# A change to a kernel

A Trainium2 kernel in raw Bass. Each change is traced through the code before it is run; then its result is given, and at the end why.

## The inputs

From the reference program:

~~~python
D_MODEL = 2048
BATCH = 1
SEQ = 256
DEPTH = 1
N_HEADS = 16
HEAD_DIM = 128
ATTN_WIDTH = N_HEADS * HEAD_DIM
MOBA_BLOCK = 256
MOBA_TOPK = 3
Q_CHUNK = 64
CONV_WIDTH = 1024
CONV_KERNEL = 31
D_FF = 5632
LN_EPS = 1e-5
DN_ALPHA = (2 * DEPTH) ** 0.25
DN_BETA = (8 * DEPTH) ** -0.25
IN_SPLITS = [ATTN_WIDTH, ATTN_WIDTH, ATTN_WIDTH, 2 * CONV_WIDTH, D_MODEL, D_MODEL]
IN_COLS = sum(IN_SPLITS)
kernel_name = "moba_conformer_gated_hybrid_deepnorm"
_drawn_inputs = setup_inputs
def setup_inputs(seed: int = 0) -> dict:
    key = jax.random.key(seed)
    ks = jax.random.split(key, 24)
    f32 = jnp.float32
    nrm = lambda k, shape, s: jax.random.normal(k, shape, f32) * s
    gain = lambda k, n: 1.0 + nrm(k, (DEPTH, n), 0.02)
    bias = lambda k, n: nrm(k, (DEPTH, n), 0.02)
    return {
        "x": jax.random.normal(ks[0], (BATCH, SEQ, D_MODEL), f32),
        "ln1_g": gain(ks[1], D_MODEL), "ln1_b": bias(ks[2], D_MODEL),
        "ffn1_wg": nrm(ks[3], (DEPTH, D_MODEL, D_FF), D_MODEL ** -0.5),
        "ffn1_wu": nrm(ks[4], (DEPTH, D_MODEL, D_FF), D_MODEL ** -0.5),
        "ffn1_wd": nrm(ks[5], (DEPTH, D_FF, D_MODEL), DN_BETA * D_FF ** -0.5),
        "w_in": nrm(ks[6], (DEPTH, D_MODEL, IN_COLS), D_MODEL ** -0.5),
        "conv_dw": nrm(ks[7], (DEPTH, CONV_KERNEL, 1, CONV_WIDTH), CONV_KERNEL ** -0.5),
        "conv_db": bias(ks[8], CONV_WIDTH),
        "conv_ln_g": gain(ks[9], CONV_WIDTH), "conv_ln_b": bias(ks[10], CONV_WIDTH),
        "w_conv_out": nrm(ks[11], (DEPTH, CONV_WIDTH, D_MODEL), DN_BETA * CONV_WIDTH ** -0.5),
        "w_attn_out": nrm(ks[12], (DEPTH, ATTN_WIDTH, D_MODEL), DN_BETA * ATTN_WIDTH ** -0.5),
        "w_out": nrm(ks[13], (DEPTH, D_MODEL, D_MODEL), DN_BETA * D_MODEL ** -0.5),
        "ln2_g": gain(ks[14], D_MODEL), "ln2_b": bias(ks[15], D_MODEL),
        "ffn2_wg": nrm(ks[16], (DEPTH, D_MODEL, D_FF), D_MODEL ** -0.5),
        "ffn2_wu": nrm(ks[17], (DEPTH, D_MODEL, D_FF), D_MODEL ** -0.5),
        "ffn2_wd": nrm(ks[18], (DEPTH, D_FF, D_MODEL), DN_BETA * D_FF ** -0.5),
        "ln3_g": gain(ks[19], D_MODEL), "ln3_b": bias(ks[20], D_MODEL),
    }
def setup_inputs(seed=0):
    import zlib
    import numpy as np
    out = dict(_drawn_inputs(seed))
    spreads = {}
    factors = {'ln1_g': 2.681,
     'ln1_b': 2.69,
     'conv_db': 8.0,
     'conv_ln_g': 160.699,
     'conv_ln_b': 168.867,
     'ln2_g': 2.757,
     'ln2_b': 2.718,
     'ln3_g': 24.644,
     'ln3_b': 24.365}
    for name, (base, spread) in spreads.items():
        noise = np.random.default_rng([zlib.crc32(name.encode()), seed]).standard_normal(out[name].shape)
        drawn = base * np.exp(spread * noise) if base else spread * noise
        out[name] = __import__('jax').numpy.asarray(drawn.astype(out[name].dtype))
    for name, factor in factors.items():
        out[name] = (out[name] * factor).astype(out[name].dtype)
    return out
~~~

## The kernel

This version passes the check below. Parts that the changes do not touch are left out, as marked.

~~~python
from contextlib import ExitStack
import numpy as np
import concourse.bass as bass
from concourse import mybir
F32 = mybir.dt.float32
F32R = mybir.dt.float32r
ACT = mybir.ActivationFunctionType
ALU = mybir.AluOpType
AX_X = mybir.AxisListType.X
P = 128
D = 2048
T = 256
TT = T // P
FF = 5632
H = 16
DH = 128
# ... lines 17 to 22 left out
COLS = 512
UK = 2
# ... lines 25 to 31 stand in the diff
KF = FF // P
UF = KF // UK
KC = CC // P
UC = KC // UK
NFF = FF // COLS
ND = D // COLS
BLK = COLS // P
HG = 4
NG = H // HG
NORM_ORDER = ((0, 0), (0, 1), (1, 0), (1, 1), (0, 2), (0, 3), (1, 2), (1, 3))
SC = 3 * P
STEP = 32
QD = P // STEP
GK = 4
# ... lines 46 to 50 left out
A11, A21, A12, A22, S1, S2, S3, S4 = range(8)
BX, BY, BZ, BW = range(4)
# ... lines 53 to 78 stand in the diff
        self.at, self.first, self.load_at, self.row_no, self.sum_no, self.tail = {}, {}, {}, {}, {}, []
        self.order, self.freed, self.begin, self.rows_end = [], [], [], []
        n = rows = sums = 0
        for f in range(2):
# ... lines 83 to 85 left out
                self.load_at[f, 0, g] = len(self.order)
                self.load(f, "gu"[g // PIECES], 0, g % PIECES, n + g)
# ... lines 88 to 97 stand in the diff
                    else:
                        j, c = rows_of(b)[name]
                        self.load(f, "d", c, j, self.at[f, b, last])
# ... lines 101 to 114 left out
    def load(self, f, matrix, chunk, piece, last):
        self.order.append((f, matrix, chunk, piece))
        self.freed.append(last)
    def slots(self):
        where, wait, count, seen = [], [], [], [0] * SLOTS
# ... lines 120 to 126 stand in the diff
                count.append(seen[x])
                free[x] = self.freed[k]
# ... lines 129 to 150 left out
        earlier = sum(self.raw(k) == s for k in range(j))
# ... lines 152 to 163 left out
    conv_in = Segment(None, 4 * UD, 4, 1)
# ... lines 165 to 171 left out
def build(nc, stream, groups, xT, x, ln, conv_ln, conv_w, conv_b, consts, out):
    conv_in, first_q, heads, gates, attn_out, conv_out, mix_out = segments()
    G = Groups()
# ... lines 175 to 178 left out
    with ctx:
# ... lines 180 to 194 left out
        res = place("res", [P, TT, D])
# ... lines 196 to 200 left out
        at = [x_at]
# ... lines 202 to 205 left out
        xF_hi = ffn("xF_hi", [P, 8, 2 * GK, P], F32R)
# ... lines 207 to 210 left out
        hT_hi = ffn("hT_hi", [P, 2 * BLK, T], F32R)
        hT_lo = ffn("hT_lo", [P, 2 * BLK, T], F32R)
# ... lines 213 to 216 left out
        c_sb = ffn("c_sb", [P, TT, COLS])
# ... lines 218 to 220 left out
        act_sb = place("act_sb", [P, TT, COLS])
        h_in = place("h_in", [P, TT, QD, BLK, STEP], at=act_at)
        ident = place("ident", [P, P])
        stats = place("stats", [P, TT, ND, 6])
        mv = place("mv", [P, TT, 2])
# ... lines 226 to 234 left out
        ln_gb = {0: place("ln1_gb", [P, 2, D], at=more_at)}
        ln_gb[2] = ln_gb[0]
        at = [hid_at]
# ... lines 238 to 255 left out
        ln_gb[1] = place("ln2_gb", [P, 2, D], at=x_at + 4 * S1 * 2 * GK * P)
# ... lines 257 to 260 left out
        acc = ctx.enter_context(nc.psum_tensor("acc", [P, 4, COLS], F32))
        tb = ctx.enter_context(nc.psum_tensor("tb", [P, 4, COLS], F32))
        def sem(name):
            return ctx.enter_context(nc.semaphore(name))
# ... lines 265 to 280 left out
        g_used = sem("g_used")
# ... lines 282 to 286 left out
        emptied = sem("emptied")
# ... lines 288 to 292 left out
        gated_ffn = sem("gated_ffn")
        upped = sem("upped")
        multiplied = sem("multiplied")
        squared = sem("squared")
# ... lines 297 to 303 stand in the diff
        ident_loaded = sem("ident_loaded")
        gb_loaded = sem("gb_loaded")
# ... lines 306 to 310 left out
        var_ready = sem("var_ready")
        rstd_ready = sem("rstd_ready")
# ... lines 313 to 334 left out
        b_ln1 = 0
# ... lines 336 to 350 left out
        def wait_lo(engine, n):
            if n < HALVES:
                engine.wait_ge(half_lo, 2 * (n + 1))
            else:
# ... lines 355 to 366 stand in the diff
            n = ((A11, A12), (A21, A22))[t][p // 2]
            blocks = slice(GK * (p % 2), GK * (p % 2 + 1))
            return xF_hi[:, n, blocks], xF_lo[:, n, blocks]
        def source(f, b, name):
            return g_raw[slot_of[G.load_at[f, b, name]]]
        def row_banks(b, name):
# ... lines 373 to 380 stand in the diff
        bank_sets = (acc, tb)
        def f32(ap):
            return ap.bitcast(F32)
# ... lines 384 to 475 left out
        def _(act):
# ... lines 477 to 520 left out
            def g_split(n, source):
                if n >= RING:
                    act.wait_ge(g_used, n - RING + 1)
                if N1 <= n < N1 + RING:
                    act.wait_ge(unit_used, max(u for u in range(mix_out.unit(ND - 1, UD)) if (u + SPLIT0) % SPLIT // 2 == n % RING) + 1)
                act.activation(g_hi[:, n % RING], source[:], ACT.Copy).then_inc(g_hi_ready, 1)
            def loaded(k):
                act.wait_ge(g_loaded[slot_of[k]], 16 * loads_before(k))
            def silu(f, b):
                act.wait_ge(g_used, after_up(f, b))
                if ups(f, b):
                    act.wait_ge(h_lo, TT * ups(f, b))
                for t in range(TT):
# ... lines 534 to 540 stand in the diff
                    act.wait_ge(s_made, 4 * f + n + 1)
                    act.activation(xF_hi[:, s_n], raw_F[:, s_n], ACT.Copy).then_inc(x_hi, 1)
# ... lines 543 to 551 left out
            def split_loaded(f, b, name, load):
                loaded(G.load_at[f, b, load])
                split(f, b, name, load)
            def split_sum(f, b, name, load, total):
                act.wait_ge(t_ready, G.sum_no[f, b, total])
                split(f, b, name, load)
            def seed(f, b, name):
                j, c = rows_of(b)[name]
                if name == "D1" or (name == "D4" and b == 1):
                    if b > 1:
                        act.wait_ge(upped, TT * ((NFF - 1) * f + b - 1))
                    else:
                        act.wait_ge(multiplied, TT * ups(f, 0) + TT)
# ... lines 565 to 571 stand in the diff
                    act.wait_ge(ln_ready, 18)
                for t, bank in enumerate(row_banks(b, name)):
                    act.activation(bank, res[:, t, c * COLS:(c + 1) * COLS], ACT.Copy,
                                   scale=1.0 if j else ALPHA).then_inc(seeded, 1)
            def empty(f, b, name):
                j, c = rows_of(b)[name]
                act.wait_ge(g_used, G.at[f, b, name] + 1)
                for t, bank in enumerate(row_banks(b, name)):
                    act.activation(res[:, t, c * COLS:(c + 1) * COLS], bank, ACT.Copy).then_inc(emptied, 1)
            def fork(f, b, dst, src, behind):
# ... lines 582 to 588 stand in the diff
                X, Y, Z, W = (tb[:, bank] for bank in (BX, BY, BZ, BW))
                split_loaded(f, b, "P1", "qa")
                split_sum(f, b, "P5", "qa", "T1")
# ... lines 592 to 611 left out
            def full_block(f, b):
                X, Y, Z, W = (bank_sets[b % 2][:, bank] for bank in (BX, BY, BZ, BW))
# ... lines 614 to 643 left out
                split_loaded(f, b, "P2a", "ga")
                split_loaded(f, b, "P2b", "gb")
                seed(f, b, "D4")
# ... lines 647 to 693 stand in the diff
            for q, blocks in enumerate((slice(0, 2), slice(2, 4), slice(4, 8))):
                act.wait_ge(x_loaded[q], 16)
                act.activation(xF_hi[:, A11:A21 + 1, blocks], x_stage[:, blocks].rearrange("p k (t n) -> p t k n", t=TT),
                               ACT.Copy).then_inc(x_hi, 1)
                for h in ((0,), (1,), (2, 3))[q]:
                    two = slice(2 * (h % 2), 2 * (h % 2) + 2)
                    act.wait_ge(half_loaded[h], 16)
                    act.activation(g_hi[:, h // 2, two], g_raw[slot_of[h // 2]][:, two], ACT.Copy).then_inc(half_hi, 1)
            for p in (2, 3):
                act.wait_ge(x_loaded[p + 1], 16)
                for t in range(TT):
                    act.activation(piece(p, t)[0], x_stage[:, GK * p:GK * (p + 1), t * P:(t + 1) * P],
                                   ACT.Copy).then_inc(x_hi, 1)
# ... lines 707 to 718 left out
            def conv_ahead(n):
                hi(conv_in, 0, *((0, 1, 2, 3), (4,), (5,), (6,), (7,))[n])
# ... lines 721 to 826 left out
        def _(dve):
            steps = [0]
            pieces_done = [0]
            def lo(seg, i, *units):
                for j in units:
                    dve.wait_ge(hi_ready, seg.unit(i, j) + 1)
                    s = seg.split(j)
                    dve.tensor_tensor(w_lo[:, s], raw[:, seg.raw(j)], f32(w_hi[:, s]),
                                      ALU.subtract).then_inc(lo_ready, 1)
# ... lines 836 to 840 left out
            def block_lo(dst, hi_part, bank, done):
                dve.wait_ge(lhs_hi, done)
                dve.tensor_tensor(dst, tb[:, bank].rearrange("p (b n) -> p b n", b=BLK), f32(hi_part),
                                  ALU.subtract).then_inc(lhs_lo, 1)
# ... lines 845 to 856 left out
            def lo_group(f, b, name, load):
                g_lo_of(G.at[f, b, name], source(f, b, load))
# ... lines 859 to 878 left out
            def up_rows(f, b, t):
                bank, n = ((BZ, 2), (BW, 3))[t]
                behind = ("P3b", "P5b")[t] if is_full(b) else ("P3", "u3")[t]
                dve.wait_ge(forked, forks(f, b, n))
                dve.wait_ge(g_used, G.at[f, b, behind] + 1)
                dve.tensor_tensor(c_sb[:, t], bank_sets[b % 2][:, bank], c_sb[:, t], ALU.subtract).then_inc(upped, 1)
            def hidden_lo(f, b):
                for t in range(TT):
                    dve.wait_ge(h_hi, TT * ups(f, b) + t + 1)
                    dve.tensor_tensor(by_step(hT_lo, b, t), h_in[:, t], f32(by_step(hT_hi, b, t)),
                                      ALU.subtract).then_inc(h_lo, 1)
            def half_sums_before(f, b):
                qa, ra, ua = (source(f, b, name) for name in ("qa", "ra", "ua"))
                load_done(f, b, "ra")
                split_done(f, b, "P1")
                add(qa, qa, ra)
                load_done(f, b, "ua")
                dve.wait_ge(t_ready, G.sum_no[f, b, "T1"])
                add(ra, ra, ua)
            def second_half_sum(f, b):
                qa = source(f, b, "qa")
                split_done(f, b, "P5")
                add(qa, qa, source(f, b, "ua"))
            def fourth_half_sum(f, b):
                qa = source(f, b, "qa")
                split_done(f, b, "P6")
                load_done(f, b, "ga")
                add(qa, qa, source(f, b, "ga"))
# ... lines 907 to 928 left out
            def full_block(f, b):
                qa, qb, ra, ua, ub, gb = (source(f, b, name) for name in ("qa", "qb", "ra", "ua", "ub", "gb"))
# ... lines 931 to 960 left out
                lo_group(f, b, "P2a", "ga")
                up_rows(f, b, 0)
                lo_group(f, b, "P2b", "gb")
# ... lines 964 to 1014 stand in the diff
                    x11, x21 = (x_stage[:, 0:2 * GK, t * P:(t + 1) * P] for t in range(TT))
                    x12, x22 = (x_stage[:, 2 * GK:4 * GK, t * P:(t + 1) * P] for t in range(TT))
# ... lines 1017 to 1027 left out
            def factor_lo(f, n):
                s_n = (S1, S3, S2, S4)[n]
                dve.wait_ge(x_hi, 7 + 4 * f + n + 1)
                dve.tensor_tensor(xF_lo[:, s_n], raw_F[:, s_n], f32(xF_hi[:, s_n]), ALU.subtract).then_inc(x_lo, 1)
# ... lines 1032 to 1038 left out
                        else:
                            factor_lo(f, m)
# ... lines 1041 to 1049 stand in the diff
                dve.scalar_tensor_tensor(out=res[:, t, cols], in0=res[:, t, cols], scalar=ALPHA, in1=acc[:, t],
                                         op0=ALU.mult, op1=ALU.add).then_inc(acc_out[0], 1)
            def row_stats(t, c, cols, use):
                dve.wait_ge(acc_out[0], 2 * use + t + 1)
                return dve.bn_stats(stats[:, t, c], res[:, t, cols])
            def finish_stats(t, last, groups):
                dve.wait_ge(ln_step, step(last))
# ... lines 1057 to 1063 stand in the diff
                pieces_done[0] += len(pieces)
# ... lines 1065 to 1071 stand in the diff
                    dve.wait_ge(ln_step, mark)
                    dve.scalar_tensor_tensor(out=res[:, t, cols], in0=act_sb[:, p % 2], scalar=rstd[:, t],
                                             in1=gb[:, 1, cols], op0=ALU.mult, op1=ALU.add).then_inc(ln_ready, 1)
            last_cols = slice((ND - 1) * COLS, D)
            def norm(n, b0, ahead, last_rows, dst):
                gb = ln_gb[n]
                def piece_lo(m):
                    t, p = NORM_ORDER[m]
                    hi_part, lo_part = dst(p, t)
# ... lines 1081 to 1091 stand in the diff
                dve.wait_ge(rstd_ready, rs[0] + 2)
                norm_pieces(1, (0, 1), gb)
# ... lines 1094 to 1103 left out
                ahead(4)
                norm_pieces(1, (3,), gb)
# ... lines 1106 to 1122 stand in the diff
                return row_stats(t, ND - 1, last_cols, use)
            rs = [0]
            def rows_before(seg, i, u0, ahead, between):
                cols = bass.ds(COLS * (i - 1), COLS)
# ... lines 1127 to 1134 left out
            for q, blocks in enumerate((slice(0, 2), slice(2, 4), slice(4, 8))):
                dve.wait_ge(x_hi, q + 1)
                dve.tensor_tensor(xF_lo[:, A11:A21 + 1, blocks], x_stage[:, blocks].rearrange("p k (t n) -> p t k n", t=TT),
                                  f32(xF_hi[:, A11:A21 + 1, blocks]), ALU.subtract).then_inc(x_lo, 1)
                for h in ((0,), (1,), (2, 3))[q]:
                    two = slice(2 * (h % 2), 2 * (h % 2) + 2)
                    dve.wait_ge(half_hi, h + 1)
                    dve.tensor_tensor(g_lo[:, h // 2, two], g_raw[slot_of[h // 2]][:, two],
                                      f32(g_hi[:, h // 2, two]), ALU.subtract).then_inc(half_lo, 1)
            for p in (2, 3):
                for t in range(TT):
                    dve.wait_ge(x_hi, 3 + 2 * (p - 2) + t + 1)
                    dve.tensor_tensor(piece(p, t)[1], x_stage[:, GK * p:GK * (p + 1), t * P:(t + 1) * P],
# ... lines 1148 to 1159 stand in the diff
                    tile_full(conv_in, 0, c, last, t)
                    dve.tensor_tensor(act_sb[:, t], act_sb[:, t], acc[:, 2 + t], ALU.mult).then_inc(acc_out[1], 1)
# ... lines 1162 to 1289 left out
            with dve.Fori(1, ND) as i:
                rows_before(mix_out, i, u0_mix, lambda: lo(mix_out, i, 0, 1, 2, 3), lambda: None)
# ... lines 1292 to 1323 stand in the diff
            def add_from_hbm(f, b, onto, name, ready):
                k = G.load_at[f, b, name]
# ... lines 1326 to 1332 stand in the diff
                    hidden_out(f, b)
                    hidden_in(f, b)
# ... lines 1335 to 1341 left out
            for n in range(4 * TT):
                if n == 3 * TT:
                    round_trips(1)
                pool.wait_ge(var_ready, n + 1)
# ... lines 1346 to 1348 left out
        def _(pe):
            def product(out_ap, x, k, rows, s, b, begin, end):
                cols = slice(b * COLS, (b + 1) * COLS)
# ... lines 1352 to 1379 left out
            def rows_out(seg, u0, x, behind_last, tail):
                g = groups_of(seg.n)
                with pe.Fori(1, ND) as i:
                    chunk(seg, i - 1, 0, seg.n, 0, x, i + (u0 - 1), groups=g[-tail:])
                    chunk(seg, i, 0, seg.n, 0, x, i + u0, groups=g[:-tail])
                chunk(seg, ND - 1, 0, seg.n, 0, x, u0 + ND - 1, groups=[range(g[-tail][0], seg.n)], after=behind_last)
# ... lines 1386 to 1400 left out
            def product_group(f, b, name, bank, factor, half=0, begin=False):
                n = G.at[f, b, name]
                wait_lo(pe, n)
                for blk in range(GK):
                    mm = mm3(bank, xF_hi[:, factor, GK * half + blk], xF_lo[:, factor, GK * half + blk], n, blk,
                             begin and blk == 0, blk == GK - 1)
                mm.then_inc(g_used, 1)
            def plain_group(f, b, name, banks, p, second=None):
                n = G.at[f, b, name]
                wait_lo(pe, n)
                for t in range(TT):
                    if t and second:
                        second()
                    for blk in range(GK):
                        mm = mm3(banks[t], piece(p, t)[0][:, blk], piece(p, t)[1][:, blk], n, blk, False, blk == GK - 1)
                mm.then_inc(g_used, 1)
            def plain_half(f, use, ready, after):
                n = G.first[f, 0] + PIECES * use
                banks = (acc[:, BZ], acc[:, BW]) if use else (acc[:, 0], acc[:, 1])
                for pair in ((0, 1), (2, 3)):
                    for t in range(TT):
                        if f and use == 0 and pair[0] == 0:
                            pe.wait_ge(acc_out[0], TT * (u0_mix + ND - 1) + t + 1)
                        for p in pair:
                            if t == 0 and not (f == 0 and use == 0 and p < HALVES):
                                wait_lo(pe, n + p)
                            for half in range(2):
# ... lines 1428 to 1431 left out
                                for blk in (2 * half, 2 * half + 1):
                                    mm = mm3(banks[t], piece(p, t)[0][:, blk], piece(p, t)[1][:, blk], n + p, blk,
                                             p == 0 and blk == 0, p == PIECES - 1 and blk == GK - 1)
                                if t == 1 and half == 1:
                                    mm.then_inc(g_used, 1)
                                if (2 * p + half, t) in after:
                                    after[(2 * p + half, t)]()
            def wait_fork(f, b, n):
                pe.wait_ge(forked, forks(f, b, n))
            def wait_empty(f, b, name):
                pe.wait_ge(emptied, TT * (G.row_no[f, b, name] + 1))
            def down_tile(n, bank, j, t, begin, end, after={}):
                for blk in range(GK):
                    cols = slice(t * P, (t + 1) * P)
# ... lines 1446 to 1453 stand in the diff
                n, (j, c) = G.at[f, b, name], rows_of(b)[name]
                wait_lo(pe, n)
                pe.wait_ge(h_lo, TT * ups(f, j) + TT)
                for t, bank in enumerate(row_banks(b, name)):
                    pe.wait_ge(seeded, TT * G.row_no[f, b, name] + t + 1)
                    mm = down_tile(n, bank, j, t, False, True)
                mm.then_inc(g_used, 1)
            def first_block(f):
                b = 1
                X, Y, Z, W = (tb[:, bank] for bank in (BX, BY, BZ, BW))
# ... lines 1464 to 1479 left out
            def full_block(f, b):
                X, Y, Z, W = (bank_sets[b % 2][:, bank] for bank in (BX, BY, BZ, BW))
# ... lines 1482 to 1500 left out
                product_group(f, b, "P4a", X, A22, 0)
                product_group(f, b, "P2a", Y, A12, 0)
# ... lines 1503 to 1555 stand in the diff
            def ffn(f, ready, after, behind):
                plain_half(f, 0, ready, after)
                if f:
                    pe.wait_ge(acc_out[1], 2 * u1_end)
                plain_half(f, 1, {}, {})
                pe.wait_ge(x_lo, 11 + 4 * f)
# ... lines 1562 to 1570 stand in the diff
                pe.wait_ge(ln_ready, r0 + n + 1)
                if b0 or n >= 4:
# ... lines 1573 to 1585 left out
            def first_turn():
                pe.wait_ge(ident_loaded, 16)
# ... lines 1588 to 1591 left out
            def turn_conv(n):
                for t in range(TT):
                    pe.wait_ge(acc_out[1], 2 * n + t + 1)
                    if n == 1:
# ... lines 1596 to 1601 stand in the diff
            chunk(conv_in, 0, 3 * UD, UD, 1, xT, 1)
            chunk(first_q, 0, 0, UD, 0, xT, u0_q, after={(3, 0): lambda: turn_conv(1)})
            pe.wait_ge(ch_ready, 4)
            with pe.Fori(0, NG) as g:
# ... lines 1606 to 1624 left out
                def outputs():
                    pe.wait_ge(pT_ready, HG * g + HG)
                    for h in range(HG):
                        o = tb[:, h // 2, (h % 2) * T:(h % 2 + 1) * T]
                        cols = slice(h * DH, (h + 1) * DH)
                        pe.matmul(o, vt[:, 0, cols], pT[:, h, 0:T], start=True, stop=False)
                        mm = pe.matmul(o[:, P:T], vt[:, 1, cols], pT[:, h, T:SC], start=False, stop=True)
# ... lines 1632 to 1725 left out
~~~

## The check

Each version is built for the chip and then run in the instruction-level simulator with its race detector on. The run must end, and the outputs must be finite and agree with the reference within bounds. A version can fail by a data race, a semaphore race, a deadlock, NaN or inf, wrong values, a read of memory that it has not written, or a refusal by the build. The simulator fills memory that was never written with NaN and refuses most reads of bytes that still belong to an earlier tile.

## Change 1, to the kernel above

~~~diff
--- before.py
+++ after.py
@@ -25,7 +25,7 @@
 UNIT = UK * COLS
 RAW = 4
 SPLIT = 8
-SPLIT0 = 4
+SPLIT0 = 2
 GROUP = 4
 KD = D // P
 UD = KD // UK
@@ -53,26 +53,25 @@
 FULL = ("P1a", "P1b", "D1", "D2", "P5a", "P5b", "P6a", "P3a", "P6b", "P3b", "P7a", "P7b", "D3", "P4a", "P2a", "P2b",
         "D4", "P4b")
 FIRST = ("P1", "P5", "P2", "u1", "P6", "u3", "P7", "P3", "g1", "D3", "P4", "g3", "D4")
-LAST = ("P1", "D1", "P5", "P2", "u1", "P6", "u3", "P7", "P3", "g1", "P4", "g3")
 HALF_SOURCE = {"P1": "qa", "P5": "qa", "P6": "qa", "P4": "qa", "P7": "ra", "P3": "ua", "P2": "ga", "u1": "rb", "u3": "ub",
                "g1": "qb", "g3": "gb"}
 FULL_LOADS = {"qa": "P4a", "qb": "P4b", "ra": "P7a", "D1": "D1", "ua": "P3a", "D2": "D2", "rb": "P7b", "ub": "P3b",
               "D3": "D3", "gb": "P2b", "ga": "P2a", "D4": "D4"}
 FIRST_LOADS = {"qa": "P4", "ra": "P7", "ua": "P3", "ga": "u3", "rb": "u1", "ub": "u3", "qb": "g1", "D3": "D3", "gb": "g3",
                "D4": "D4"}
-LAST_LOADS = {"qa": "P4", "ra": "P7", "D1": "D1", "ua": "P3", "ga": "u3", "rb": "u1", "ub": "u3", "qb": "g1", "gb": "g3"}
 WEIGHTS = {"qa": ("g", 0), "qb": ("g", 1), "ga": ("g", 2), "gb": ("g", 3), "ra": ("u", 0), "rb": ("u", 1), "ua": ("u", 2),
            "ub": ("u", 3)}
 FULL_SUMS = ("T1a", "T3a", "T2a", "T2b", "T4b")
 HALF_SUMS = ("T1", "T3", "T2", "T4")
-TAIL = ((8, 3), (9, 0), (9, 1), (9, 2), (10, 0), (10, 1), (10, 2), (9, 3), (10, 3))
+TAIL = ((9, 0), (9, 1), (10, 0), (10, 1), (10, 2), (10, 3))
+TAIL_SEEDS = ((0, 0), (0, 1), (1, 0), (1, 1), (2, 0), (3, 0), (2, 1), (3, 1))
 def is_full(b):
-    return 2 <= b < NFF - 1
+    return 2 <= b < NFF
 def rows_of(b):
     if b == 1:
         return {"D3": (0, 0), "D4": (0, 1)}
     if b == NFF - 1:
-        return {"D1": (b - 2, 2)}
+        return {"D1": (b - 2, 2), "D2": (b - 2, 3), "D3": (b - 1, 2), "D4": (b - 1, 3)}
     return {"D1": (b - 2, 2), "D2": (b - 2, 3), "D3": (b - 1, 0), "D4": (b - 1, 1)}
 class Groups:
     def __init__(self):
@@ -88,10 +87,10 @@
             n += PLAIN
             for b in range(1, NFF):
                 self.first[f, b] = n
-                groups = FIRST if b == 1 else LAST if b == NFF - 1 else FULL
+                groups = FIRST if b == 1 else FULL
                 for g, name in enumerate(groups):
                     self.at[f, b, name] = n + g
-                for name, last in (FIRST_LOADS if b == 1 else LAST_LOADS if b == NFF - 1 else FULL_LOADS).items():
+                for name, last in (FIRST_LOADS if b == 1 else FULL_LOADS).items():
                     self.load_at[f, b, name] = len(self.order)
                     if name in WEIGHTS:
                         self.load(f, WEIGHTS[name][0], b, WEIGHTS[name][1], self.at[f, b, last])
@@ -120,7 +119,7 @@
         for f in range(2):
             free = {x: n - SLOTS for n, x in enumerate((4, 5, 0, 1, 2, 3) if f else (0, 1, 4, 5, 2, 3))}
             for k in range(self.begin[f][1], self.begin[f + 1][1]):
-                x = min(free, key=lambda y: free[y])
+                x = min((4, 5) if not f and k >= self.begin[1][1] - 2 else free, key=lambda y: free[y])
                 where.append(x)
                 wait.append(free[x] if free[x] >= 0 else None)
                 seen[x] += 1
@@ -297,7 +296,10 @@
         h_hi = sem("h_hi")
         h_lo = sem("h_lo")
         rows_done = sem("rows_done")
-        row0_full = sem("row0_full")
+        rows_full = sem("rows_full")
+        tail_seeded = sem("tail_seeded")
+        tail_out = sem("tail_out")
+        h_turned = sem("h_turned")
         hid_out = [sem(f"hid_out{t}") for t in range(TT)]
         hid_in = [sem(f"hid_in{t}") for t in range(TT)]
         res_loaded = sem("res_loaded")
@@ -355,12 +357,12 @@
                 engine.wait_ge(g_lo_ready, lo_count(n))
         def ups(f, b):
             return NFF * f + b
-        def rows_count(f, c):
-            return TT * (ND * f + c + 1)
         def forks(f, b, n):
             return 4 * ((NFF - 1) * f + b - 1) + n + 1
         def fulls(f, b):
-            return 16 * ((NFF - 3) * f + b - 1)
+            return 16 * ((NFF - 2) * f + b - 1)
+        def trips(f, b):
+            return (NFF - 1) * f + b
         def after_up(f, b):
             return G.tail[f] if b == NFF - 1 else G.first[f, b + 1]
         def piece(p, t):
@@ -373,8 +375,13 @@
             z = name in ("D1", "D4")
             banks = bank_sets[(b - 1) % 2]
             return [banks[:, bank] for bank in ((BZ, BW) if z else (BX, BY))]
-        def tail_banks(c):
-            return [(tb, tb, acc, acc)[c][:, 2 * (0, 1, 0, 1)[c] + t] for t in range(TT)]
+        def tail_bank(c, t):
+            return (tb if c < 2 else acc)[:, 2 * t + c % 2]
+        def last_turn(t):
+            return acc[:, (BY, BX)[t]].rearrange("p (b n) -> p b n", b=BLK)
+        def last_hidden(tensor, t):
+            n = BLK * ((NFF - 1) % 2)
+            return tensor[:, n:n + BLK, t * P:(t + 1) * P]
         def by_step(tensor, b, t):
             n = BLK * (b % 2)
             return tensor[:, n:n + BLK, t * P:(t + 1) * P].rearrange("p b (a n) -> p a b n", a=QD)
@@ -534,7 +541,7 @@
                     act.activation(act_sb[:, t], bank_sets[b % 2][:, t if b == 0 else (BY, BX)[t]], ACT.Silu).then_inc(gated_ffn, 1)
             def hidden_hi(f, b):
                 for t in range(TT):
-                    act.wait_ge(hid_in[t], 16 * QD * (ups(f, b) + 1))
+                    act.wait_ge(hid_in[t], 16 * QD * (trips(f, b) + 1))
                     act.activation(by_step(hT_hi, b, t), h_in[:, t], ACT.Copy).then_inc(h_hi, 1)
             def factors_hi(f):
                 for n, s_n in enumerate((S1, S3, S2, S4)):
@@ -565,7 +572,7 @@
                 elif name == "D2" or b == 1:
                     act.wait_ge(gated_ffn, TT * ups(f, b - 1) + TT)
                 else:
-                    act.wait_ge(emptied, TT * (G.row_no[f, b, {"D3": "D2", "D4": "D1"}[name]] + 1))
+                    act.wait_ge(emptied, TT * (G.row_no[f, b, "D1" if name == "D4" and b < NFF - 1 else "D2"] + 1))
                 if j == 0 and f == 0:
                     act.wait_ge(res_loaded, 16)
                 if j == 0 and f == 1:
@@ -582,7 +589,7 @@
                 act.wait_ge(g_used, G.at[f, b, behind] + 1)
                 act.activation(dst, src, ACT.Copy).then_inc(forked, 1)
             def save(f, b, t, behind):
-                act.wait_ge(hid_out[t], 16 * ups(f, b))
+                act.wait_ge(hid_out[t], 16 * trips(f, b))
                 fork(f, b, c_sb[:, t], bank_sets[b % 2][:, BX], behind)
             def first_block(f):
                 b = 1
@@ -647,47 +654,48 @@
                 split_loaded(f, b, "D4", "D4")
                 empty(f, b, "D3")
                 split_sum(f, b, "P4b", "qb", "T4b")
-            def last_block(f):
+            def silu_last(f, t):
                 b = NFF - 1
-                X, Y, Z, W = (acc[:, bank] for bank in (BX, BY, BZ, BW))
-                split_loaded(f, b, "P1", "qa")
-                seed(f, b, "D1")
-                split_loaded(f, b, "D1", "D1")
-                empty(f, b - 1, "D4")
-                split_sum(f, b, "P5", "qa", "T1")
-                silu(f, b - 1)
-                split_loaded(f, b, "P2", "ga")
-                fork(f, b, Y, X, "P1")
-                split_loaded(f, b, "u1", "rb")
-                empty(f, b, "D1")
-                split_sum(f, b, "P6", "qa", "T2")
-                act.wait_ge(emptied, TT * (G.row_no[f, b - 1, "D4"] + 1))
-                fork(f, b, Z, W, "P5")
-                split_loaded(f, b, "u3", "ub")
-                split_sum(f, b, "P7", "ra", "T3")
-                split_loaded(f, b, "P3", "ua")
-                save(f, b, 0, "P6")
-                split_loaded(f, b, "g1", "qb")
-                hidden_hi(f, b - 1)
-                split_sum(f, b, "P4", "qa", "T4")
-                save(f, b, 1, "P7")
-                split_loaded(f, b, "g3", "gb")
+                act.wait_ge(g_used, G.at[f, b, ("P2b", "P4b")[t]] + 1)
+                act.wait_ge(h_lo, TT * ups(f, b))
+                act.activation(act_sb[:, t], bank_sets[b % 2][:, (BY, BX)[t]], ACT.Silu).then_inc(gated_ffn, 1)
+            def hidden_hi_last(f):
+                for t in range(TT):
+                    act.wait_ge(h_turned, TT * f + t + 1)
+                    act.activation(last_hidden(hT_hi, t), last_turn(t), ACT.Copy).then_inc(h_hi, 1)
+            def seed_last(f, first, last):
+                for c, t in TAIL_SEEDS[first:last]:
+                    act.activation(tail_bank(c, t), res[:, t, c * COLS:(c + 1) * COLS], ACT.Copy).then_inc(tail_seeded, 1)
             def tail(f):
                 b = NFF - 1
-                for g in range(len(TAIL)):
+                def split_tail(g):
                     k = G.load_at[f, "tail", g]
                     loaded(k)
                     g_split(G.tail[f] + g, g_raw[slot_of[k]])
-                    if g == 2:
-                        silu(f, b)
-                    if g == 4:
-                        hidden_hi(f, b)
+                silu_last(f, 0)
+                split_tail(0)
+                split_tail(1)
+                empty(f, b, "D4")
+                act.wait_ge(emptied, TT * G.rows_end[f])
+                seed_last(f, 0, 4)
+                split_tail(2)
+                silu_last(f, 1)
+                split_tail(3)
+                hidden_hi_last(f)
+                split_tail(4)
+                act.wait_ge(h_lo, TT * ups(f, b) + TT)
+                act.wait_ge(upped, TT * ((NFF - 1) * f + b))
+                seed_last(f, 4, 8)
+                split_tail(5)
+                if f == 0:
+                    for c in (2, 3):
+                        act.wait_ge(rows_full, ND * f + c + 1)
+                        act.activation(res[:, 0, c * COLS:(c + 1) * COLS], tail_bank(c, 0), ACT.Copy).then_inc(tail_out, 1)
             def ffn(f):
                 plain_block_rest(f)
                 first_block(f)
-                for b in range(2, NFF - 1):
+                for b in range(2, NFF):
                     full_block(f, b)
-                last_block(f)
                 tail(f)
             def loads_before(k):
                 return slot_count[k] - sum(slot_of[h] == slot_of[k] for h in range(HALVES))
@@ -964,51 +972,35 @@
                 lo_group(f, b, "D4", "D4")
                 up_rows(f, b, 1)
                 lo_group(f, b, "P4b", "qb")
-            def last_block(f):
+            def gate_last(f, t):
                 b = NFF - 1
-                lo_group(f, b, "P1", "qa")
-                lo_group(f, b, "D1", "D1")
-                half_sums_before(f, b)
-                lo_group(f, b, "P5", "qa")
-                second_half_sum(f, b)
-                gate_rows(f, b - 1)
-                lo_group(f, b, "P2", "ga")
-                lo_group(f, b, "u1", "rb")
-                lo_group(f, b, "P6", "qa")
-                fourth_half_sum(f, b)
-                lo_group(f, b, "u3", "ub")
-                lo_group(f, b, "P7", "ra")
-                lo_group(f, b, "P3", "ua")
-                lo_group(f, b, "g1", "qb")
-                hidden_lo(f, b - 1)
-                lo_group(f, b, "P4", "qa")
-                up_rows(f, b, 0)
-                lo_group(f, b, "g3", "gb")
-                up_rows(f, b, 1)
-            def rows_out(f, c):
-                cols = slice(c * COLS, (c + 1) * COLS)
-                dve.wait_ge(g_used, G.tail[f] + TAIL.index((NFF - 1, c)) + 1)
-                for t in range(TT):
-                    add_to_rows(f, c, t)
-                for t in range(TT):
-                    dve.wait_ge(rows_done, rows_count(f, c) - TT + t + 1)
-                    dve.bn_stats(stats[:, t, c], res[:, t, cols])
-            def add_to_rows(f, c, t):
-                cols = slice(c * COLS, (c + 1) * COLS)
-                dve.wait_ge(emptied, TT * G.rows_end[f])
-                dve.tensor_tensor(res[:, t, cols], res[:, t, cols], tail_banks(c)[t], ALU.add).then_inc(rows_done, 1)
+                dve.wait_ge(gated_ffn, TT * ups(f, b) + t + 1)
+                dve.wait_ge(upped, TT * ((NFF - 1) * f + b - 1) + t + 1)
+                dve.scalar_tensor_tensor(out=act_sb[:, t], in0=act_sb[:, t], scalar=0.5, in1=c_sb[:, t],
+                                         op0=ALU.mult, op1=ALU.mult).then_inc(multiplied, 1)
+            def hidden_lo_last(f):
+                for t in range(TT):
+                    dve.wait_ge(h_hi, TT * ups(f, NFF - 1) + t + 1)
+                    dve.tensor_tensor(last_hidden(hT_lo, t), last_turn(t), f32(last_hidden(hT_hi, t)),
+                                      ALU.subtract).then_inc(h_lo, 1)
             def tail(f):
-                b = NFF - 1
-                for g in range(len(TAIL)):
+                def lo_tail(g):
                     g_lo_of(G.tail[f] + g, g_raw[slot_of[G.load_at[f, "tail", g]]])
-                    if g == 2:
-                        gate_rows(f, b)
-                    if g == 4:
-                        hidden_lo(f, b)
-                for c in range(ND - 1):
-                    if f == 0 and c == ND - 2:
-                        lo(conv_in, 0, 0, 1)
-                    rows_out(f, c)
+                gate_last(f, 0)
+                lo_tail(0)
+                lo_tail(1)
+                lo_tail(2)
+                gate_last(f, 1)
+                lo_tail(3)
+                hidden_lo_last(f)
+                lo_tail(4)
+                lo_tail(5)
+            def stats_last(f, t, c):
+                if t == 0:
+                    dve.wait_ge(rows_full, ND * f + c + 1)
+                else:
+                    dve.wait_ge(g_used, G.tail[f] + 2 + c + 1)
+                return dve.bn_stats(stats[:, t, c], tail_bank(c, t))
             def factor_sum(f, n):
                 m = 4 * f
                 if f == 0:
@@ -1041,9 +1033,8 @@
             def ffn(f):
                 plain_block_rest(f)
                 first_block(f)
-                for b in range(2, NFF - 1):
+                for b in range(2, NFF):
                     full_block(f, b)
-                last_block(f)
                 tail(f)
             def add_rows(t, cols, seg, i, uses):
                 tile_full(seg, i, 0, seg.n - 1, t)
@@ -1057,7 +1048,7 @@
                 done = step(dve.bn_aggr(mv[:, t], stats[:, t, 0:groups].rearrange("p a b -> p (a b)")))
                 dve.wait_ge(ln_step, done)
                 dve.tensor_scalar(var_eps[:, t], mv[:, t, 1:2], EPS, None, ALU.add).then_inc(var_ready, 1)
-            def norm_pieces(t, pieces, gb):
+            def norm_pieces(t, pieces, gb, source=None):
                 marks = []
                 if pieces_done[0]:
                     dve.wait_ge(ln_ready, pieces_done[0])
@@ -1065,7 +1056,8 @@
                 for p in pieces:
                     cols = slice(p * COLS, (p + 1) * COLS)
                     marks.append(step(dve.scalar_tensor_tensor(
-                        out=act_sb[:, p % 2], in0=res[:, t, cols], scalar=mv[:, t, 0:1], in1=gb[:, 0, cols],
+                        out=act_sb[:, p % 2], in0=source(p, t) if source else res[:, t, cols], scalar=mv[:, t, 0:1],
+                        in1=gb[:, 0, cols],
                         op0=ALU.subtract, op1=ALU.mult)))
                 for p, mark in zip(pieces, marks):
                     cols = slice(p * COLS, (p + 1) * COLS)
@@ -1081,11 +1073,9 @@
                     block_lo(lo_part, hi_part, 2 * t + p % 2, b0 + m + 1)
                 ahead(0)
                 finish_stats(0, last_rows(0), ND)
-                ahead(5)
                 dve.wait_ge(gb_loaded, 32 * (n + 1))
                 dve.wait_ge(rstd_ready, rs[0] + 1)
                 norm_pieces(0, (0, 1), gb)
-                ahead(6)
                 piece_lo(0)
                 finish_stats(1, last_rows(1), ND)
                 piece_lo(1)
@@ -1106,17 +1096,6 @@
                 piece_lo(6)
                 piece_lo(7)
                 rs[0] += 2
-            def ffn_last_rows(f):
-                def last_rows(t):
-                    c = ND - 1
-                    if t == 0:
-                        dve.wait_ge(row0_full, f + 1)
-                    else:
-                        dve.wait_ge(g_used, G.tail[f] + len(TAIL))
-                    add_to_rows(f, c, t)
-                    dve.wait_ge(rows_done, rows_count(f, c) - TT + t + 1)
-                    return dve.bn_stats(stats[:, t, c], res[:, t, last_cols])
-                return last_rows
             def mix_last_rows(t):
                 use = u0_mix + ND - 1
                 add_rows(t, last_cols, mix_out, ND - 1, use)
@@ -1148,12 +1127,48 @@
                                       f32(piece(p, t)[0]), ALU.subtract).then_inc(x_lo, 1)
                 g_lo_of(p, g_raw[slot_of[p]])
             ffn(0)
-            def conv_ahead(n):
-                lo(conv_in, 0, *((), (4,), (5,), (6,), (7,), (2,), (3,))[n])
+            def norm_first(gb):
+                def piece_lo(m):
+                    t, p = NORM_ORDER[m]
+                    hi_part, lo_part = to_xT(p, t)
+                    block_lo(lo_part, hi_part, 2 * t + p % 2, b_ln1 + m + 1)
+                last = [stats_last(0, 0, c) for c in range(ND)][-1]
+                finish_stats(0, last, ND)
+                dve.wait_ge(gb_loaded, 32)
+                dve.wait_ge(rstd_ready, rs[0] + 1)
+                norm_pieces(0, (0, 1), gb, tail_bank)
+                lo(conv_in, 0, 0, 1)
+                stats_last(0, 1, 0)
+                stats_last(0, 1, 1)
+                stats_last(0, 1, 2)
+                piece_lo(0)
+                lo(conv_in, 0, 2)
+                piece_lo(1)
+                finish_stats(1, stats_last(0, 1, 3), ND)
+                lo(conv_in, 0, 3)
+                dve.wait_ge(rstd_ready, rs[0] + 2)
+                norm_pieces(1, (0,), gb, tail_bank)
+                norm_pieces(1, (1,), gb, tail_bank)
+                piece_lo(2)
+                dve.wait_ge(tail_out, 2)
+                norm_pieces(0, (2,), gb)
+                piece_lo(3)
+                lo(conv_in, 0, 4)
+                norm_pieces(0, (3,), gb)
+                piece_lo(4)
+                lo(conv_in, 0, 5)
+                norm_pieces(1, (2,), gb, tail_bank)
+                piece_lo(5)
+                lo(conv_in, 0, 6)
+                norm_pieces(1, (3,), gb, tail_bank)
+                lo(conv_in, 0, 7)
+                piece_lo(6)
+                piece_lo(7)
+                rs[0] += 2
             def to_xT(p, t):
                 blocks, cols = slice(BLK * p, BLK * (p + 1)), slice(t * P, (t + 1) * P)
                 return xT_hi[:, blocks, cols], xT_lo[:, blocks, cols]
-            norm(0, b_ln1, conv_ahead, ffn_last_rows(0), to_xT)
+            norm_first(ln_gb[0])
             def conv_value(c, last, use):
                 for t in range(TT):
                     dve.wait_ge(acc_out[0], 2 * use + t + 1)
@@ -1292,32 +1307,35 @@
                 lo(mix_out, i, 4, 5, 6, 7)
             n2, k2 = G.first[1, 0], G.load_at[1, 0, 0]
             def up_ahead(n):
-                for g in ((0, 1), (2,), (), (3,), (), (), ())[n]:
+                for g in ((0, 1), (2,), (), (3,), ())[n]:
                     g_lo_of(n2 + g, g_raw[slot_of[k2 + g]])
             norm(1, b_ln2, up_ahead, mix_last_rows, piece)
             ffn(1)
-            last_rows = ffn_last_rows(1)
-            finish_stats(0, last_rows(0), ND)
+            gb = ln_gb[2]
+            finish_stats(0, [stats_last(1, 0, c) for c in range(ND)][-1], ND)
             dve.wait_ge(gb_loaded, 96)
             dve.wait_ge(rstd_ready, rs[0] + 1)
-            norm_pieces(0, (0, 1), ln_gb[2])
-            finish_stats(1, last_rows(1), ND)
-            norm_pieces(0, (2, 3), ln_gb[2])
+            norm_pieces(0, (0, 1), gb, tail_bank)
+            stats_last(1, 1, 0)
+            norm_pieces(0, (2, 3), gb, tail_bank)
+            stats_last(1, 1, 1)
+            stats_last(1, 1, 2)
+            finish_stats(1, stats_last(1, 1, 3), ND)
             dve.wait_ge(rstd_ready, rs[0] + 2)
-            norm_pieces(1, (0, 1), ln_gb[2])
-            norm_pieces(1, (2, 3), ln_gb[2])
+            norm_pieces(1, (0, 1), gb, tail_bank)
+            norm_pieces(1, (2, 3), gb, tail_bank)
         @block.gpsimd
         def _(pool):
             nc.gpsimd.memset(minus_half[:], -0.5).then_inc(half_ready, 1)
             pool.wait_ge(half_ready, 1)
             def hidden_out(f, b):
                 for t in range(TT):
-                    pool.wait_ge(squared, TT * ups(f, b) + t + 1)
+                    pool.wait_ge(squared, TT * trips(f, b) + t + 1)
                     pool.dma_start(bounce[t].rearrange("a p c b n -> (a p) (c b n)"),
                                  h_sq[:, t].rearrange("p c b n -> p (c b n)")).then_inc(hid_out[t], 16)
             def hidden_in(f, b):
                 for t in range(TT):
-                    pool.wait_ge(hid_out[t], 16 * (ups(f, b) + 1))
+                    pool.wait_ge(hid_out[t], 16 * (trips(f, b) + 1))
                     for c in range(QD):
                         pool.dma_start(h_in[STEP * c:STEP * (c + 1), t].rearrange("p a b n -> p a (b n)"),
                                      bounce[t, :, :, c].rearrange("a p b n -> p a (b n)")).then_inc(hid_in[t], 16)
@@ -1326,7 +1344,7 @@
                 pool.dma_start(out=source(f, b, onto)[:].rearrange("p k n -> p (k n)"), in_=groups[k],
                                accum_op=ALU.add).then_inc(ready, 16)
             def round_trips(f):
-                for b in range(NFF):
+                for b in range(NFF - 1):
                     if is_full(b + 1):
                         pool.wait_ge(g_lo_ready, lo_count(G.at[f, b + 1, "P1b"]))
                         add_from_hbm(f, b + 1, "qb", "rb", t1b_ready)
@@ -1446,8 +1464,6 @@
                     mm = mm3(bank, hT_hi[:, BLK * (j % 2) + blk, cols], hT_lo[:, BLK * (j % 2) + blk, cols], n, blk,
                              begin and blk == 0, end and blk == GK - 1)
                     if blk in after:
-                        if blk == GK - 1:
-                            mm.then_inc(g_used, 1)
                         after[blk]()
                 return mm
             def row_group(f, b, name):
@@ -1503,53 +1519,36 @@
                 product_group(f, b, "P2b", Y, A12, 1)
                 row_group(f, b, "D4")
                 product_group(f, b, "P4b", X, A22, 1)
-            def last_block(f):
-                b = NFF - 1
-                X, Y, Z, W = (acc[:, bank] for bank in (BX, BY, BZ, BW))
-                wait_empty(f, b - 1, "D3")
-                product_group(f, b, "P1", X, A11, begin=True)
-                row_group(f, b, "D1")
-                wait_empty(f, b - 1, "D4")
-                product_group(f, b, "P5", W, S1, begin=True)
-                wait_fork(f, b, 0)
-                product_group(f, b, "P2", Y, A12)
-                wait_fork(f, b, 1)
-                plain_group(f, b, "u1", (Z, W), 1)
-                product_group(f, b, "P6", X, S2)
-                plain_group(f, b, "u3", (Z, W), 3)
-                wait_fork(f, b, 2)
-                product_group(f, b, "P7", X, S3)
-                product_group(f, b, "P3", Z, S4)
-                plain_group(f, b, "g1", (Y, X), 1, lambda: wait_fork(f, b, 3))
-                product_group(f, b, "P4", X, A22)
-                plain_group(f, b, "g3", (Y, X), 3)
+            def turn_hidden(f, t):
+                pe.wait_ge(ident_loaded, 16)
+                pe.wait_ge(multiplied, TT * ups(f, NFF - 1) + t + 1)
+                for n in range(BLK):
+                    mm = pe.transpose(last_turn(t)[:, n], act_sb[:, t, n * P:(n + 1) * P], ident[:])
+                mm.then_inc(h_turned, 1)
             def tail(f, behind):
                 n, b = G.tail[f], NFF - 1
-                pe.wait_ge(upped, TT * ((NFF - 1) * f + b))
-                for g, (j, c) in enumerate(TAIL[:-2]):
-                    wait_lo(pe, n + g)
-                    if (j, c) == (b - 1, 0):
-                        pe.wait_ge(gated_ffn, TT * ups(f, b - 1) + TT)
-                    if (j, c) == (b - 1, 1):
-                        wait_empty(f, b, "D1")
-                    if (j, c) == (b - 1, 2):
-                        pe.wait_ge(gated_ffn, TT * ups(f, b) + TT)
-                    if (j, c) == (b, 0):
-                        pe.wait_ge(h_lo, TT * ups(f, b) + TT)
-                    for t, bank in enumerate(tail_banks(c)):
-                        mm = down_tile(n + g, bank, j, t, g < 4, j == b)
-                    mm.then_inc(g_used, 1)
-                m = n + len(TAIL) - 2
-                bank0, bank1 = tail_banks(ND - 1)
-                wait_lo(pe, m)
-                down_tile(m, bank0, b - 1, 0, False, False)
-                wait_lo(pe, m + 1)
-                down_tile(m + 1, bank0, b, 0, False, True).then_inc(row0_full, 1)
-                down_tile(m, bank1, b - 1, 1, False, False).then_inc(g_used, 1)
-                if behind:
-                    down_tile(m + 1, bank1, b, 1, False, True, {1: behind[0], GK - 1: behind[1]})
-                else:
-                    down_tile(m + 1, bank1, b, 1, False, True).then_inc(g_used, 1)
+                for c in range(2):
+                    wait_lo(pe, n + c)
+                    for t in range(TT):
+                        pe.wait_ge(tail_seeded, len(TAIL_SEEDS) * f + TAIL_SEEDS.index((c, t)) + 1)
+                        mm = down_tile(n + c, tail_bank(c, t), b - 1, t, False, False)
+                        if t == 1:
+                            mm.then_inc(g_used, 1)
+                        if c == 0:
+                            turn_hidden(f, t)
+                pe.wait_ge(h_lo, TT * ups(f, b) + TT)
+                m = n + 2
+                for t in range(TT):
+                    for c in range(ND):
+                        if t == 0:
+                            wait_lo(pe, m + c)
+                        if c >= 2:
+                            pe.wait_ge(tail_seeded, len(TAIL_SEEDS) * f + TAIL_SEEDS.index((c, t)) + 1)
+                        if t == 1 and c == ND - 1 and behind:
+                            behind[0]()
+                            down_tile(m + c, tail_bank(c, t), b, t, False, True, {1: behind[1]}).then_inc(g_used, 1)
+                        else:
+                            down_tile(m + c, tail_bank(c, t), b, t, False, True).then_inc(g_used if t else rows_full, 1)
             def fill(bank):
                 pe.matmul(bank, xF_hi[:, 0, 0], xF_hi[:, 0, 0:GK].rearrange("p k n -> p (k n)"), start=True, stop=True,
                           skip_group_check=True)
@@ -1562,9 +1561,8 @@
                 fill(tb[:, BY])
                 fill(tb[:, BZ])
                 first_block(f)
-                for b in range(2, NFF - 1):
+                for b in range(2, NFF):
                     full_block(f, b)
-                last_block(f)
                 tail(f, behind)
             def turn_piece(n, r0, b0):
                 t, p = NORM_ORDER[n]
@@ -1596,6 +1594,7 @@
                         pe.wait_ge(ch_ready, t + 1)
                     turn_act(t, t)
             after, ready = turns_behind(0, b_ln1)
+            pe.wait_ge(tail_out, 2)
             chunk(conv_in, 0, 0, UD, 0, xT, u0_conv, after=after, ready=ready)
             chunk(conv_in, 0, UD, UD, 1, xT, 0)
             chunk(conv_in, 0, 2 * UD, UD, 0, xT, u0_conv + 1, after={(3, 0): lambda: turn_conv(0)})
~~~

### Trace

1. Hunks in order.
   - `SPLIT0` goes 4 to 2. `LAST` and `LAST_LOADS` go, `TAIL` has six groups, `TAIL_SEEDS` is new, and `is_full` covers b = 2..10 (NFF = 5632/512 = 11).
   - `rows_of(10)` has four rows. The last two loads of f = 0 are pinned to slots 4 and 5.
   - Semaphores `rows_full`, `tail_seeded`, `tail_out`, `h_turned` replace `row0_full`.
   - `trips` counts 10 round trips per f; `fulls` uses NFF-2.
   - `tail_bank`, `last_turn`, `last_hidden` name `acc`/`tb` banks and hT halves.
   - ACT: `silu_last`, `hidden_hi_last`, `seed_last`, a new `tail`.
   - DVE: `gate_last`, `hidden_lo_last`, `stats_last`, `norm_first`, `norm_pieces` with a `source`.
   - Pool: `round_trips` covers b = 0..9.
   - PE: `turn_hidden`, a new `tail`, a wait on `tail_out` before conv.

2. Row coverage. Are all (j, c) pairs summed? Block 9 covers (7,2), (7,3), (8,0), (8,1). Block 10 covers (8,2), (8,3), (9,2), (9,3). `TAIL` holds (9,0), (9,1), (10,0..3). Nothing is missing or doubled.

3. Seeds in block 10. D3 rereads chunk 2, written by D1's `empty`; D4 rereads chunk 3, written by D2's. Both wait for D2's `emptied` count, which follows D1's. Banks are tb X/Y for D2/D3 and Z/W for D1/D4, already drained at that count. Closed.

4. Counters. Full blocks 2..10 number 9, so `fulls(0,10)` = 144 and `fulls(1,2)` = 160, which is contiguous. `trips(0,9)` = 9, `trips(1,0)` = 10; `save` at b = 10 waits `hid_out` 160, ten trips. `gate_last` raises `multiplied` but not `squared`, which matches `TT * trips(...)` in the pool. The body of `gate_rows` is left out. `upped` still counts ten blocks per f, so `gate_last` at f = 0 waits 18 + t + 1.

5. Ring. Groups per f: 8 + 13 + 9·18 + 6 = 189, taking PLAIN as 8. With a ring of 4, tail groups 183..188 use entries 3,0,1,2,3,0. Conv units 0,1 at slots 2,3 lie on entry 1 and 2,3 on entry 2, whose last groups are 185 and 186, ahead of 187 and 188. `SPLIT0 = 2` fits N1 = 189 ≡ 1, as 4 fitted 186 ≡ 2. The `hi` waits are left out.

6. `act_sb` and `h_in` appear to share memory (`at=act_at`). Can `silu_last` overwrite unread h_in? It waits `h_lo, TT * ups(f, b)`, all readers through block 9. `turn_hidden` waits `multiplied`, so act_sb row t is final before PE reads it. The hT half 0 held block 8; its last uses, D1 and D2 of block 10, precede the transposes in PE order, and the Trainium skill has matmuls complete in program order, so `h_turned` covers them.

7. Bank reuse in time. With BX..BW = 0..3, `last_turn(0)` is acc 1 and `last_turn(1)` is acc 0. Each gate bank was read by `silu_last(t)` before `multiplied` rises. ACT reads the turned bank under `h_turned`, DVE under `h_hi`. `seed_last(f, 4, 8)` writes acc 0, 1, 2, 3 in the order (2,0), (3,0), (2,1), (3,1), after `h_lo` and `upped`. The data accesses are ordered.

8. Written-bits of the seeded banks. PE adds to a seed with `down_tile(m + c, tail_bank(c, t), b, t, False, True)`: begin is False, so no matmul clears or sets bits first. The Trainium skill's PSUM page says a ScalarE write changes no bits, and that a matmul without `first_mm` adds where the bit is set and overwrites where it is clear. Are bits set in each bank?
   - tb 0..3 (seeds (0,·), (1,·)): last written by block 9's products and block 10's row groups over all 512 columns. `fill` set Y and Z early on; nothing transposes there before the tail. Set, so c = 0 and 1 add properly.
   - acc 2 and 3 (BZ, BW): up products, full width. Set.
   - acc 1 and acc 0: the last PE writes are `pe.transpose(last_turn(t)[:, n], ...)` for n = 0..3, four 128-column fp32 transposes in one 2 KiB bank.

9. Follow acc 0 and 1. Each transpose must overwrite old gate sums, whose bits are set, so it must start a group. Here a start clears bits over the whole 2 KiB bank for all four quadrants, since each transpose writes all 128 partitions. After n = 0, columns 0..127 are set. n = 1 clears all and sets 128..255. After n = 3 only 384..511 remain set. The data stays, so `hidden_hi_last` and `hidden_lo_last` read correct transposes.
   If instead the transposes did not start a group, fp32 output would accumulate on the gate values and the hidden block itself would be wrong. Neither reading saves the seed and the hidden together.

10. Does a full-width matmul reset those bits before the seed is used? PE order after `turn_hidden(f, 0)`: (9,0) t = 1 into tb 2, `turn_hidden(f, 1)`, (9,1) into tb 1 and tb 3, the wait on `h_lo`, (10,0) into tb 0, (10,1) into tb 1, then (10,2) t = 0 into acc 0 and (10,3) t = 0 into acc 1. No matmul touches acc 0 or 1 in between, and `fill` is called only near the start of `ffn`, on tb. So the first matmul of (10,2) t = 0 overwrites columns 0..383 of the seed and adds only in 384..511. The same holds for (10,3).

11. Size of the effect. The seed is `res` for token rows 0..127, chunks 2 and 3: residual plus FFN blocks 0..9. In 768 of 2048 columns it is replaced by block 10's contribution alone. ACT copies that into `res`, and `stats_last` feeds it to the layer norm. In f = 1 the same loss reaches the output directly. Everything stays finite and every byte is written.

12. Remaining places. `stats_last(0, 0, 2)` on DVE and the ACT copy of acc 0 both start on `rows_full` 3: two reads of one bank unordered by each other, and likewise acc 1. The Trainium skill counts read against read as a collision on the chip; bytes are unchanged, and the code printed does not show whether the race detector reports reads only. This is a possible earlier stop, not a certain one.

13. Conv after the tail: chunk 0 into acc waits `tail_out` 2. The tb turns reuse banks whose norm reads are covered by `ln_ready`. DVE's `stats_last(0, 1, 3)` needs the last tile, whose `behind` turns need `ln_ready` from `norm_pieces(0, (0, 1), ...)`, issued earlier. No cycle appears in the printed lines.

14. Weighing. The lost seed in acc 0 and acc 1 follows on every schedule: four bank-clearing transposes, then accumulation onto an ACT-written seed. The read/read bank overlap is second and only possible. The forecast is finite but wrong values.

Verdict before the run: it gives wrong values (chance of passing: 10 in 100).

### Result

The version failed with a data race.

~~~text
PsumBankConflict: PSUM bank conflict (core 0): Activation READ(acc) and the earlier DVE READ(acc) both use PSUM bank 0, partitions 0-31, and nothing orders them: the earlier instruction is DVE instruction #342 and engine Activation is only synchronized with DVE instructions through #338.
Prior Instruction I-4944 : DVE BNStats wait:S[rows_full]>=3 out=[dt.float32@stats_73_set+12:[[48, 128], [1, 6]]] in=[dt.float32@acc_set:[[2048, 128], [1, 512]]] 
Current Instruction I-2347 : ACT Activation wait:S[rows_full]>=3 out=[dt.float32@res_54_set+1024:[[4096, 128], [1, 512]]] in=[dt.float32@acc_set:[[2048, 128], [1, 512]], 0, 1, 0] func=ActivationFunctionType.Copy  update:S[tail_out]++1
~~~

## Trying a fix

Step 12 found it: DVE #342, `stats_last(0, 0, 2)`, and the `tail_out` copy both read `acc` bank 0 on `rows_full` 3; bank 1 repeats this. ACT needs `var_ready` 1, raised after all four reads. The lost bits of steps 9 and 10 need full-width fills before the seeds.

~~~diff
--- before.py
+++ after.py
@@ -662,5 +662,5 @@
             def hidden_hi_last(f):
                 for t in range(TT):
-                    act.wait_ge(h_turned, TT * f + t + 1)
+                    act.wait_ge(h_turned, (TT + 1) * f + t + 1)
                     act.activation(last_hidden(hT_hi, t), last_turn(t), ACT.Copy).then_inc(h_hi, 1)
             def seed_last(f, first, last):
@@ -686,4 +686,5 @@
                 act.wait_ge(h_lo, TT * ups(f, b) + TT)
                 act.wait_ge(upped, TT * ((NFF - 1) * f + b))
+                act.wait_ge(h_turned, (TT + 1) * (f + 1))
                 seed_last(f, 4, 8)
                 split_tail(5)
@@ -691,4 +692,5 @@
                     for c in (2, 3):
                         act.wait_ge(rows_full, ND * f + c + 1)
+                        act.wait_ge(var_ready, 1)
                         act.activation(res[:, 0, c * COLS:(c + 1) * COLS], tail_bank(c, 0), ACT.Copy).then_inc(tail_out, 1)
             def ffn(f):
@@ -1538,4 +1540,8 @@
                             turn_hidden(f, t)
                 pe.wait_ge(h_lo, TT * ups(f, b) + TT)
+                for c in (2, 3):
+                    mm = pe.matmul(tail_bank(c, 0), hT_hi[:, 0, 0:P], hT_hi[:, 0:2].rearrange("p k n -> p (k n)"),
+                                   start=True, stop=True, skip_group_check=True)
+                mm.then_inc(h_turned, 1)
                 m = n + 2
                 for t in range(TT):
~~~

`var_ready` 1 follows the statistics of both shared banks and waits for nothing later on ACT, so it closes the conflict without a cycle. The fills start after `h_lo`, read the finished half of `hT_hi`, and set every column's bit before ACT seeds. `h_turned` now counts three per `f`, and its waits agree. A race, bank overlap or count in the norm or the left-out lines, hidden until now, is the main risk. Chance of passing: 69 in 100.

The patched version passed the check.

The run confirms that the whole patch passes; it was not run on a chip. The `var_ready` wait cures the read conflict: both ACT copies now follow DVE's row-0 statistics. The kept `rows_full` wait beside it adds no order. Given up are the overlap of those reads and, before `seed_last(f, 4, 8)`, freedom from two extra matmuls. The fills were not tested alone, so neither the lost seed nor its cure is proven by itself.

## Why change 1 failed

The deciding rule comes from the Trainium skill's PSUM page: two engines on one bank and quadrant conflict, reads against reads included. A shared producer's count puts each reader behind PE and neither behind the other.

Before the change, DVE's `add_to_rows` was the printed reader of the tail's sums, and no printed ACT line copied them out of PSUM.

A chip would be harmed if the reads overlap: the page measured `PSUM_COLLISION` and wrong data for ScalarE-read with VectorE-read.

The trace in hindsight. Step 12 found the very pair. It then let it go with "the code printed does not show whether the race detector reports reads only", and step 14 ranked it "only possible". The page cited there lists reads against reads as a collision. In the printed lines neither reader waits for the other's read, so the lack of order was visible in print. The conflict stops the run in the first tail, while wrong values wait for the output comparison.

The lost seed of steps 8 to 11 was not run by itself, so it is likely, not shown. The patched version writes both banks full width after the transposes and before the seeds, which answers that reasoning, but its pass does not show what the check would say without those fills.

To carry over. When a change gives two engines the same producer semaphore to read one PSUM bank in the same quadrant, look for waits that order one reader behind the other, directly or through another engine; unordered reads there are a bank conflict, and the check stops on it before any wrong value is compared.
